# A change to a kernel

A Trainium2 kernel in raw Bass. Each change is traced through the code before it is run; then its result is given, and at the end why.

## The inputs

From the reference program:

~~~python
D_MODEL = 1024
BATCH = 1
SEQ = 256
DEPTH = 2
GRID_W = 64
CTX_LEN = 256
EPS = 1e-6
POOL_WIDTH = 512
POOL_WINDOWS = (2, 4, 8, 16)
POOL_GROUP = POOL_WIDTH // len(POOL_WINDOWS)
HY_WIDTH = 512
HY_EMB = 33
HY_BANDS = (HY_EMB - 1) // 2
HY_FILTER_HIDDEN = 64
MLA_HEADS = 8
QK_NOPE = 64
QK_ROPE = 32
QK_DIM = QK_NOPE + QK_ROPE
V_HEAD = 64
Q_LORA = 384
KV_LORA = 256
MLA_SCALE = QK_DIM ** -0.5
ROPE_BASE = 10000.0
Q_BLOCK = 128
D_FF = 4 * D_MODEL
N_BRANCH = 3
N_MOD = 6
OFF_POOL = 0
OFF_HY = OFF_POOL + POOL_WIDTH
OFF_Q = OFF_HY + 3 * HY_WIDTH
OFF_KV = OFF_Q + Q_LORA
OFF_GATE = OFF_KV + KV_LORA + QK_ROPE
D_IN = OFF_GATE + N_BRANCH * D_MODEL
kernel_name = 'hybrid_pool_hyena_mla_prefix_dit'
~~~

The reference program's inputs, by name, type and shape:

~~~text
x: float32 [1, 256, 1024]
c: float32 [1, 1024]
ctx: float32 [1, 256, 1024]
c_ctx: float32 [1024]
w_mod: float32 [2, 1024, 6144]
b_mod: float32 [2, 6144]
norm1_g: float32 [2, 1024]
norm2_g: float32 [2, 1024]
w_in: float32 [2, 1024, 5792]
pool_w: float32 [2, 4, 128, 128]
pool_scale: float32 [2, 512]
pool_out: float32 [2, 512, 1024]
hy_conv_w: float32 [2, 3, 1536]
hy_conv_b: float32 [2, 1536]
hy_f_w1: float32 [2, 33, 64]
hy_f_b1: float32 [2, 64]
hy_f_freq1: float32 [2, 64]
hy_f_w2: float32 [2, 64, 64]
hy_f_b2: float32 [2, 64]
hy_f_freq2: float32 [2, 64]
hy_f_w3: float32 [2, 64, 1024]
hy_decay: float32 [2, 2, 512]
hy_bias: float32 [2, 512]
hy_out: float32 [2, 512, 1024]
q_norm_g: float32 [2, 384]
w_uq: float32 [2, 384, 768]
kv_norm_g: float32 [2, 256]
w_ukv: float32 [2, 256, 1024]
w_o: float32 [2, 512, 1024]
w_out: float32 [2, 1024, 1024]
w_ff1: float32 [2, 1024, 4096]
w_ff2: float32 [2, 4096, 1024]
final_g: float32 [1024]
~~~

## The kernel

This version passes the check below. Parts that the changes do not touch are left out, as marked.

~~~python
import numpy as np
import concourse.bass as bass
from concourse import mybir
from contextlib import ExitStack
D = 1024
KB = D // 128
GATE_PARTS = {"c0": 0, "c1": 4, "a0": 0, "a1": 2, "a2": 4, "b0": 0, "b1": 3, "b2": 6}
B_PARTS = ("b0", "b1", "b2")
SEQ = 256
CTX = 256
T = SEQ + CTX
DEPTH = 2
EPS = 1e-6
POOL_WINDOWS = (2, 4, 8, 16)
HY = 512
HYB = HY // 128
# ... lines 17 to 19 left out
NOPE = 64
ROPE = 32
QK = NOPE + ROPE
VH = 64
QL = 384
QB = QL // 128
KVL = 256
# ... lines 27 to 30 left out
OFF_HY = 512
OFF_Q = OFF_HY + 3 * HY
OFF_KV = OFF_Q + QL
OFF_GATE = OFF_KV + KVL + ROPE
VECTORS = 6
GROUPS = DEPTH * VECTORS
SLOTS = 4
AHEAD = 3
MOD_FIRST = 2 * KB
PAIR_SLOTS = 4
WAVE = 4
WAVE_BANKS = (2, 3, 0, 1)
MOD_SLOTS = 2
MOD_COLS = D // 4
PAD = 8
NFREQ = 2 * SEQ // 2
SHIFT = 48
ROOM = 64
def _phases():
    out = []
# ... lines 51 to 57 stand in the diff
            ("uq", "MMM"), ("ukv", "MM"), ("gate_c1", "MMMM"),
            ("wo", with_mods("MMmmMMmm")),
            ("pool", with_mods("MMmmMMmm")),
            ("gate_a0", with_mods("MMmm")), ("gate_a1", with_mods("MMmm")), ("pool_w", "M"),
# ... lines 62 to 70 stand in the diff
BANKS_OF = {"wo": 2, "pool_out": 2, "hy_out": 2, "ff2a": 0.5, "ff2b": 0.5, "uq": 2, "ukv": 4, "pool_w": 4}
class Phase:
    def __init__(self, layer, name, pattern, g0, act0, dve0, part0):
        self.layer, self.name = layer, name
        self.g0, self.act0, self.dve0, self.part0 = g0, act0, dve0, part0
        self.per_unit = max(1, BANKS_OF.get(name, 1))
        self.mains = pattern.count("M")
# ... lines 78 to 86 stand in the diff
        j = -1
        for kind in pattern:
            if kind == "M":
                j += 1
                order.append(("main", p.g0 + j))
# ... lines 92 to 102 stand in the diff
        if name in BY_ACT:
            act += p.results
        else:
# ... lines 106 to 111 stand in the diff
    for kind, i in order:
        if kind == "main":
# ... lines 114 to 126 stand in the diff
_COLS, _AT = {}, 0
for _name, _n in [("c", 2 * KB), ("gain", 4 * KB * 2), ("final_g", KB), ("pool_scale", DEPTH * 4),
                  ("conv_w", DEPTH * 3 * 3 * HYB), ("conv_b", DEPTH * 3 * HYB), ("hy_bias", DEPTH * HYB),
                  ("q_g", DEPTH * QB), ("kv_g", DEPTH * KVB), ("b_mod", GROUPS * KB * 2),
                  ("f_b", 2), ("f_freq", 2), ("neg_t", 2), ("not_first", 2), ("eps", 1)]:
    _COLS[_name] = (_AT, _n)
# ... lines 133 to 143 left out
def backbone(nc, x_in, units_in, pairs_in, mod_units_in, params_in, consts_in, fwd_in, inv_in, counts_in, emb_in, f_w12_in,
# ... lines 145 to 147 left out
    ctx = ExitStack()
    with ctx:
        def alloc(scope, name, shape, dt=F):
            return scope.enter_context(nc.sbuf_tensor(name, [128, *shape], dt))
        def by_layer(scope, name, blocks, shifts):
            room = alloc(scope, name, (blocks * T + ROOM,), R)
            return [room[:, at:at + blocks * T].rearrange("p (k t) -> p k t", t=T) for at in shifts]
        def sem(name):
            return ctx.enter_context(nc.semaphore(name))
        def sems(name, n=DEPTH):
            return [sem(f"{name}_{i}") for i in range(n)]
# ... lines 159 to 169 left out
        mods = alloc(ctx, "mods", (GROUPS, KB, 2))
        mod_rows = alloc(ctx, "mod_rows", (MOD_COLS,))
        mod_ring = alloc(ctx, "mod_ring", (MOD_SLOTS, 1024))
# ... lines 173 to 176 left out
        f_rl1 = alloc(ctx, "f_rl1", (DEPTH, HYB))
        f_bias = alloc(ctx, "f_bias", (DEPTH, HYB))
        def param(name, *shape):
            at, n = _COLS[name]
            v = params[:, at:at + n]
# ... lines 182 to 189 left out
        conv_w = param("conv_w", DEPTH, 3, 3 * HYB)
        conv_b = param("conv_b", DEPTH, 3 * HYB)
        hy_bias = param("hy_bias", DEPTH, HYB)
        q_g = param("q_g", DEPTH, QB)
        kv_g = param("kv_g", DEPTH, KVB)
        b_mod = param("b_mod", GROUPS, KB, 2)
# ... lines 196 to 201 left out
        KBYTE = 256
        alloc(ctx, "pad", (32,))
        with ExitStack() as s:
            lat_sq = alloc(s, "lat_sq", (QB + KVB, T))
            alloc(s, "pad_a1", (6 * KBYTE,))
# ... lines 207 to 222 left out
            f_even = [alloc(s, "f_even", (2, HY)), mod_ring[:, 0, :].rearrange("p (a b) -> p a b", b=HY)]
            f_odd = [alloc(s, "f_odd", (2, HY)), mod_ring[:, 1, :].rearrange("p (a b) -> p a b", b=HY)]
            filt0 = alloc(s, "filt0", (FILT,))
            decay = alloc(s, "decay", (2 * HY,))
        with ExitStack() as s:
            pairs_0 = alloc(s, "pairs_0", (2, KB, 256))
            alloc(s, "pad_p", (16 * KBYTE,))
            pairs_1 = alloc(s, "pairs_1", (KB, 256))
        pair_slots = [pairs_0[:, 0, :, :], pairs_0[:, 1, :, :], pairs_1[:, :, :],
                      mod_ring[:, :, :].rearrange("p a b -> p (a b)").rearrange("p (k c) -> p k c", c=256)]
        with ExitStack() as s:
            alloc(s, "pad_n", (16 * KBYTE,))
            normed = alloc(s, "normed", (KB, T))
        with ExitStack() as s:
            alloc(s, "pad_r", (40 * KBYTE,))
            q_pe = alloc(s, "q_pe", (2, T))
            k_pe = alloc(s, "k_pe", (T,))
        with ExitStack() as s:
# ... lines 241 to 251 left out
        with ExitStack() as s:
            alloc(s, "pad_c", (16 * KBYTE,))
            y = alloc(s, "y", (KB, T))
            alloc(s, "pad_d", (16 * KBYTE + 2 * ROOM,))
# ... lines 256 to 261 left out
        with ExitStack() as s:
            alloc(s, "pad_e", (32 * KBYTE,))
            z_t = alloc(s, "z_t", (T // 128, HY))
            alloc(s, "pad_f", (4 * KBYTE + 2 * ROOM,))
            spec_tmp = alloc(s, "spec_tmp", (2, HY))
            x0 = alloc(s, "x0", (HYB, T))
            z = alloc(s, "z", (HYB, T))
# ... lines 269 to 272 left out
            conv_v = sq[:, 0, :]
            mixh_of, mixl_of = ([v.rearrange("p a b -> p (a b)").rearrange("p (s c t) -> p s c t", s=2, t=SEQ) for v in at]
                                for at in (fh_of, fl_of))
            mix = sq[:, :, :].rearrange("p a b -> p (a b)").rearrange("p (c t) -> p c t", t=SEQ)
        with ExitStack() as s:
            hid_h_of = by_layer(s, "hid_h", 16, (0, SHIFT))
# ... lines 279 to 284 stand in the diff
        params_in_s, consts_in_s, h_in_s = sem("params_loaded"), sem("consts_loaded"), sems("h_loaded", 4)
        sine_in_s, f_w3_in_s, ftab_in_s = sem("sine_inputs_loaded"), sem("f_w3_loaded"), sem("ftab_loaded")
        decay_in_s = sems("decay_loaded")
        unit_loaded = sems("unit_loaded", SLOTS)
        hi_ready, lo_ready = sem("weight_hi_ready"), sem("weight_lo_ready")
        unit_done = sem("unit_multiplied")
        part_done = sem("part_multiplied")
        act_bank_free = sem("act_bank_free")
        dve_bank_free = sem("dve_bank_free")
        pair_loaded = sems("pair_loaded", PAIR_SLOTS)
        pair_done, pair_copied, pair_turned = sem("pair_multiplied"), sem("pair_rows_copied"), sem("pair_rows_turned")
        pair_added, pair_ready = sem("pair_added"), sem("pair_ready")
# ... lines 297 to 302 stand in the diff
        mod_ready = sem("mod_ready")
        silu_sig, silu_clear, silu_ready = (sem(n) for n in ("silu_sig", "silu_clear", "silu_ready"))
        h_squared, squares_added, sumsq_ready = sem("h_squared"), sem("squares_added"), sem("sumsq_ready")
        last_squared = sem("last_block_squared")
        std_ready, rstd_ready = sem("std_ready"), sem("rstd_ready")
        normed_dve, normed_pool = sem("normed_by_vector"), sem("normed_by_gpsimd")
        x_hi, x_split = sem("x_hi_ready"), sem("x_split")
        dve_step = sem("dve_step")
        pool_step = sem("pool_step")
        act_step = sem("act_step")
        f_pre, f_arg_ready, f_sin = sem("f_pre"), sem("f_arg_ready"), sem("f_sin")
        f_env, f_parts, f_abs, f_summed = (sem(n) for n in ("f_env", "f_parts", "f_abs", "f_summed"))
        f_saved = [sems("f_saved_0", 5), sems("f_saved_1", 1) * 5]
        f_taps, f_weighted, f_l1, f_l1_ready = sem("f_taps"), sem("f_weighted"), sem("f_l1"), sem("f_l1_ready")
        f_spec, f_copied = sem("f_spec"), sem("f_copied")
        lat_sq_ready = sems("lat_sq_ready")
        lat_sumsq, lat_std, lat_rstd = sems("lat_sumsq"), sems("lat_std"), sems("lat_rstd")
        kpe_rotated, kpe_ready, kpe_spread = sem("kpe_rotated"), sem("kpe_ready"), sems("kpe_spread")
# ... lines 321 to 327 stand in the diff
        pads_clear, pool_hi = sems("pads_clear"), sems("pool_hi")
        tables_loaded, conv_mid, zv_ready, z_transposed, z_copied = (sems(n) for n in ("tables_loaded", "conv_mid", "zv_ready", "z_transposed", "z_copied"))
        z_spec, z_cross, spec_ready, conv_done, hy_mixed, hy_hi, hy_ready = (sems(n) for n in ("z_spec", "z_cross", "spec_ready", "conv_done", "hy_mixed", "hy_hi", "hy_ready"))
        spec_tmp_ready = sems("spec_tmp_ready")
        relu2_ready, hid_hi, hid_ready = sem("relu2_ready"), sem("hid_hi"), sem("hid_ready")
        out_stored = sem("out_stored")
        def streams(layer):
            return [(0, slice(0, SEQ)), (1, slice(SEQ, T))] if layer == 0 else [(0, slice(0, SEQ))]
        def drained(layer, name, count=None):
# ... lines 337 to 344 stand in the diff
            engine.wait_ge(mod_ready, count - MOD_FIRST // KB)
        def unit_width(g):
            return UNIT_WIDTHS.get(g, 1024)
        def wait_result(engine, p, j, i):
            if i == p.per_unit - 1:
                engine.wait_ge(unit_done, p.g0 + j + 1)
# ... lines 351 to 365 left out
        def await_normed(engine, v, m):
            if v < 2 * DEPTH:
                engine.wait_ge(normed_dve, KB * v + m + 1)
            elif m in BY_POOL:
                engine.wait_ge(normed_pool, BY_POOL.index(m) + 1)
# ... lines 371 to 378 left out
        def _(sp):
            sp.dma_start(params[:, :], params_in).then_inc(params_in_s, 16)
            for c in range(4):
                sp.dma_start(h[:, 2 * c:2 * c + 2, :], x_in[:, 2 * c:2 * c + 2, :]).then_inc(h_in_s[c], 16)
            for kind, i in LOADS:
                if kind == "main":
                    if i >= SLOTS:
                        sp.wait_ge(lo_ready, i - SLOTS + 1)
                    n = unit_width(i)
                    sp.dma_start(raw[:, i % SLOTS, 0:n], units_in[i, :, 0:n]).then_inc(unit_loaded[i % SLOTS], 16)
                elif kind == "pair":
                    if i >= PAIR_SLOTS:
# ... lines 391 to 398 stand in the diff
                    sp.dma_start(buffer, mod_units_in[i - MOD_FIRST]).then_inc(loaded, 16)
            for m in BY_POOL[-1], KB - 2:
                await_normed(sp, 2 * DEPTH, m)
            sp.dma_start(out, h[:, :, 0:SEQ]).then_inc(out_stored, 16)
            sp.wait_ge(out_stored, 16)
        @block.gpsimd
        def _(pool):
# ... lines 406 to 474 left out
            for layer in range(DEPTH):
# ... lines 476 to 482 left out
                pool.wait_ge(o_ready[layer], HEADS // 2 * ns)
# ... lines 484 to 488 left out
                for g, w in enumerate(POOL_WINDOWS):
# ... lines 490 to 499 left out
                    at = PAD - w // 2
                    mean = sums[:, (g + 1) % 2, 0:ns, 0:SEQ]
                    chained(pool.tensor_tensor(mean, src[:, :, at:at + SEQ], counts[:, g, 0:ns, :], ALU.mult))
# ... lines 503 to 518 left out
                add_branch(layer, "hy_out")
                squares(2 * layer + 1, layer, "w_out")
                squares(2 * layer + 2, layer, "ff2b")
# ... lines 522 to 524 left out
        def _(act):
# ... lines 526 to 530 left out
            def split(g):
                if g >= UNITS:
                    return
                if g >= SLOTS:
                    act.wait_ge(unit_done, g - SLOTS + 1)
                act.wait_ge(unit_loaded[g % SLOTS], 16 * (g // SLOTS + 1))
# ... lines 537 to 545 stand in the diff
            def hi_copy(dst, src, wait, value, signal):
                act.wait_ge(wait, value)
                act.activation(dst, src, ACT.Copy).then_inc(signal, 1)
            def std(v):
                n = NORM_T[v]
                if v:
                    act.wait_ge(dve_bank_free, drained((v - 1) // 2, "w_out" if v % 2 else "ff2b"))
                    act.wait_ge(squares_added, added_before(v + 1))
# ... lines 554 to 577 left out
            def gates(layer, b):
                p = PHASES[layer, "gate_" + b]
                n = width(layer)
                m0 = GATE_PARTS[b]
                for j in range(p.mains):
                    split(p.g0 + j + AHEAD)
                    act.wait_ge(unit_done, p.g0 + j + 1)
                    act.activation(sig[:, m0 + j, 0:n], ps[:, (p.act0 + j) % 2, 0:n], ACT.Sigmoid).then_inc(act_bank_free, 1)
                    mod_events(p, j)
            def straight(layer, name):
                p = PHASES[layer, name]
                for j in range(p.mains):
                    split(p.g0 + j + AHEAD)
                    yield j, p
                    mod_events(p, j)
# ... lines 593 to 628 left out
            for g in range(2, WAVE):
                split(g)
            for m in range(KB):
# ... lines 632 to 637 left out
                elif m == 1:
                    filter_envelope(0)
                elif m == 4:
# ... lines 641 to 645 left out
            split(WAVE)
# ... lines 647 to 649 left out
            split(WAVE + 1)
# ... lines 651 to 653 left out
            split(WAVE + 2)
            filter_copy(0, 3)
            split(WAVE + 3)
            lat_square(0, 4, 2 + (PHASES[0, "kv"].dve0 + 1) % 2, 4, T)
            filter_copy(0, 4)
            filter_absolutes(1)
            split(2 * WAVE)
            for i in range(5):
                filter_copy(1, i)
            for layer in range(DEPTH):
                n = width(layer)
                ns = n // SEQ
                if layer:
                    i = 0
                    for name, nt in (("q", n), ("kv", T)):
                        for j, p in straight(layer, name):
                            lat_square(layer, i, 2 + (p.dve0 + j) % 2, p.g0 + j, nt)
                            i += 1
                    for _ in straight(layer, "kpe"):
# ... lines 673 to 680 left out
                for name in ("uq", "ukv"):
                    for _ in straight(layer, name):
# ... lines 683 to 698 left out
                for jb, (hd, s) in enumerate(jobs):
# ... lines 700 to 702 left out
                    if jb >= 3:
                        act.wait_ge(pv_done[layer], (jb - 1) // 2)
                    for half in range(2 if jobs[jb][1] == 0 else 1):
                        act.activation(probs_t[jb % 3][:, 2 * half:2 * half + 2, :],
                                       ps[:, 6 + half, :].rearrange("p (k q) -> p k q", q=SEQ), ACT.Copy).then_inc(pt_act[layer], 1)
                for _ in straight(layer, "wo"):
                    pass
                for j, p in straight(layer, "pool"):
                    act.wait_ge(unit_done, p.g0 + j + 1)
# ... lines 712 to 725 left out
                for _ in straight(layer, "pool_out"):
                    pass
                for j, p in straight(layer, "hy"):
                    third, i = divmod(j, HYB)
                    act.wait_ge(unit_done, p.g0 + j + 1)
# ... lines 731 to 740 left out
                for s, b in enumerate(B_PARTS):
                    gates(layer, b)
                    if s < ns:
                        for c in range(HYB):
                            hi_copy(mixh_of[layer][:, s, c, :], mix[:, c, :], hy_mixed[layer], HYB * s + c + 1, hy_hi[layer])
                def y_hi_copy(m):
                    hi_copy(xh_of[layer][:, m, 0:n], y[:, m, 0:n], y_added[layer], KB + m + 1, y_hi[layer])
                for j, p in straight(layer, "hy_out"):
# ... lines 749 to 753 left out
                for _ in straight(layer, "w_out"):
                    pass
                norm(2 * layer + 1)
                for half in "ab":
# ... lines 758 to 761 left out
                    for j, p in straight(layer, "ff1" + half):
                        act.wait_ge(unit_done, p.g0 + j + 1)
# ... lines 764 to 768 left out
                    for _ in straight(layer, "ff2" + half):
# ... lines 770 to 772 left out
        def _(dve):
# ... lines 774 to 784 left out
            def mod_events(p, j):
                for what, v in p.after[j]:
                    if what == "turn":
                        add_mod(v)
            def add_mod(v):
                dve.wait_ge(mod_turned, v + 1 - MOD_FIRST // KB)
# ... lines 791 to 793 left out
            def loop(layer, name, drain=None):
                p = PHASES[layer, name]
                for j in range(p.mains):
                    split(p.g0 + j + AHEAD)
                    if drain is not None:
                        drain(p, j)
                    mod_events(p, j)
            def straight(layer, name):
                p = PHASES[layer, name]
                first_bank = 0 if name in BY_ACT else 2
                r0 = p.act0 if name in BY_ACT else p.dve0
                for j in range(p.mains):
                    split(p.g0 + j + AHEAD)
# ... lines 807 to 809 left out
                    mod_events(p, j)
# ... lines 811 to 908 left out
            for layer in range(DEPTH):
# ... lines 910 to 916 left out
                if layer == 0:
# ... lines 918 to 920 left out
                    latent(WAVE, 2 + (PHASES[0, "kv"].dve0 + 1) % 2)
                    filter_l1(0)
                    split(2 * WAVE)
                    dve.wait_ge(unit_done, PHASES[0, "kpe"].g0 + 1)
                    dve.tensor_copy(k_pe_raw[0:ROPE, :], ps[0:ROPE, 2 + PHASES[0, "kpe"].dve0 % 2, :]).then_inc(dve_bank_free, 1)
                    filter_l1(1)
                else:
                    i = 0
                    for name in ("q", "kv"):
                        for _, _, _, bank in straight(layer, name):
                            latent(i, bank)
                            i += 1
                    for _, _, _, bank in straight(layer, "kpe"):
# ... lines 934 to 951 left out
                for j, i, _, bank in straight(layer, "uq"):
# ... lines 953 to 960 left out
                for j, i, _, bank in straight(layer, "ukv"):
# ... lines 962 to 998 left out
                def outputs(jb):
                    hd, s = jobs[jb]
                    if hd % 2:
                        pair = jb // 2
                        dve.wait_ge(pv_done[layer], pair + 1)
# ... lines 1004 to 1006 left out
                        dve.tensor_tensor(fl_of[layer][:, hd // 2, t], src, fh_of[layer][:, hd // 2, t].bitcast(F), ALU.subtract)\
                           .then_inc(o_ready[layer], 1)
# ... lines 1009 to 1020 left out
                def branch_out(name, b):
                    first = {"c": 0, "a": 0, "b": KB}[b]
                    for j, i, p, bank in straight(layer, name):
                        m = 2 * j + i
                        dve.wait_ge(act_bank_free, gate_drained(layer, b, m))
                        if b != "c" and first + m >= 2:
                            dve.wait_ge(y_added[layer], first + m - 1)
# ... lines 1028 to 1038 left out
                for _ in straight(layer, "pool"):
# ... lines 1040 to 1046 left out
                for _, g, _, bank in straight(layer, "pool_w"):
# ... lines 1048 to 1052 left out
                def hy_unit(third, i):
                    p = PHASES[layer, "hy"]
                    j = third * HYB + i
                    split(p.g0 + j + AHEAD)
# ... lines 1057 to 1066 left out
                    mod_events(p, j)
                for third in range(3):
                    for i in range(HYB):
# ... lines 1070 to 1073 left out
                def spectra_product(s):
                    dve.wait_ge(z_spec[layer], 4 * (s + 1))
                    if s:
                        dve.wait_ge(conv_done[layer], HYB * s)
# ... lines 1078 to 1085 left out
                def mixed(s):
                    t = slice(s * SEQ, (s + 1) * SEQ)
                    def lo(c):
                        dve.wait_ge(hy_hi[layer], HYB * s + c + 1)
                        dve.tensor_tensor(mixl_of[layer][:, s, c, :], mix[:, c, :], mixh_of[layer][:, s, c, :].bitcast(F), ALU.subtract).then_inc(hy_ready[layer], 1)
                    if s:
                        dve.wait_ge(hy_ready[layer], HYB * s)
                    for c in range(HYB):
                        dve.wait_ge(conv_done[layer], HYB * s + c // 2 * 2 + 2)
                        chained(dve.scalar_tensor_tensor(mix[:, c, :], z[:, c, t], f_bias[:, layer, c:c + 1],
                                                         ps[:, 2 + c // 2, c % 2 * SEQ:(c % 2 + 1) * SEQ], ALU.mult, ALU.add))
                        dve.scalar_tensor_tensor(mix[:, c, :], mix[:, c, :], f_rl1[:, layer, c:c + 1], x0[:, c, t],
                                                 ALU.mult, ALU.mult).then_inc(hy_mixed[layer], 1)
                        if c:
                            lo(c - 1)
                    lo(HYB - 1)
                for s, b in enumerate(B_PARTS):
# ... lines 1103 to 1107 left out
                branch_out("hy_out", "b")
                def residual(gate):
                    def drain(p, j, m):
                        bank = 2 + (p.dve0 + m) % 2
                        dve.wait_ge(unit_done, p.g0 + j + 1)
# ... lines 1113 to 1125 left out
                vectors_ready(dve, VECTORS * layer + 3)
                loop(layer, "w_out", each_unit(residual(VECTORS * layer + 2)))
                norm(2 * layer + 1)
                for half in "ab":
                    r0 = 16 * (2 * layer + (half == "b"))
                    def square(p, j, r0=r0):
                        dve.wait_ge(hid_ready, r0 + j + 1)
# ... lines 1133 to 1137 left out
                        if j == p.mains - 1:
                            hidden_lo(j)
                    def hidden_lo(i, r0=r0):
                        dve.wait_ge(hid_hi, r0 + i + 1)
                        dve.tensor_tensor(hid_l_of[layer][:, i, 0:n], relu2[:, i % 2, 0:n],
                                          hid_h_of[layer][:, i, 0:n].bitcast(F), ALU.subtract).then_inc(hid_ready, 1)
                    if layer == 0 and half == "a":
                        dve.memset(small[:, 2:3], 0.0).then_inc(hid_ready, 2)
                        dve.memset(small[:, 3:4], 0.0).then_inc(relu2_ready, 2)
                    loop(layer, "ff1" + half, square)
                    vectors_ready(dve, VECTORS * layer + 6)
# ... lines 1149 to 1154 left out
        def _(pe):
            def three(dst, w_h, w_l, m_h, m_l, first, last):
                pe.matmul(dst, w_h, m_h, start=first, stop=False)
                pe.matmul(dst, w_h, m_l, start=False, stop=False)
                return pe.matmul(dst, w_l, m_h, start=False, stop=last)
            def cols(slot, at, n=128):
                return wh[:, slot, at:at + n], wl[:, slot, at:at + n]
            def blocks(dst, slot, mh, ml, n, k0=0, count=KB, first=True, last=True, at=0, ready=None):
                for k in range(count):
                    if ready:
                        pe.wait_ge(ready[0], ready[1] + k + 1)
                    if any(mh is v for v in mixh_of):
# ... lines 1167 to 1169 left out
                    mm = three(dst, *cols(slot, at + 128 * k), *moving, first and k == 0, last and k == count - 1)
                return mm
            def mod_unit(i):
                v, k = divmod(i, KB)
                if k == 0 and v >= 4:
                    vectors_ready(pe, v - 1)
# ... lines 1176 to 1179 left out
                                   buffer[:, j * MOD_COLS:(j + 1) * MOD_COLS], start=k == 0, stop=k == KB - 1)
                mm.then_inc(mod_done, 1)
            def turn_mod(v):
                pe.wait_ge(mod_copied, v + 1 - MOD_FIRST // KB)
                for b in range(2):
                    mm = pe.matmul(ps[:, mod_bank(v), MOD_COLS + 8 * b:MOD_COLS + 8 * b + 8], mod_rows[:, b * 128:(b + 1) * 128],
# ... lines 1186 to 1195 stand in the diff
                if m >= 2:
                    pe.wait_ge(pair_added, m - 1)
                for r in range(2):
                    for j in range(4):
                        mm = pe.matmul(ps[32 * j:32 * j + 32, 4 + m % 2, 0:256], silu_wide[:, 4 * r + j, :],
                                       pair_slots[m % PAIR_SLOTS][:, 4 * r + j, :], start=r == 0, stop=r == 1)
# ... lines 1202 to 1208 left out
            def wave_step(layer, k, units, n, ready):
                pe.wait_ge(ready[0], ready[1] + k + 1)
                for g, bank in units:
# ... lines 1212 to 1216 left out
            def wave(layer, units, n, ready):
                for k in range(KB):
                    wave_step(layer, k, units, n, ready)
            def loop(layer, name, main, j0=0):
                p = PHASES[layer, name]
                for j in range(j0, p.mains):
                    pe.wait_ge(lo_ready, p.g0 + j + 1)
                    main(p, j)
                    mod_events(p, j)
            def straight(layer, name):
                p = PHASES[layer, name]
                for j in range(p.mains):
                    pe.wait_ge(lo_ready, p.g0 + j + 1)
                    yield j, p, (p.g0 + j) % SLOTS
                    mod_events(p, j)
# ... lines 1232 to 1245 left out
            def gates(layer, b):
                n = width(layer)
                def main(p, j):
                    bank = act_bank(p, j)
                    blocks(ps[:, bank, 0:n], (p.g0 + j) % SLOTS, xh_of[layer], xl_of[layer], n).then_inc(unit_done, 1)
                loop(layer, "gate_" + b, main)
# ... lines 1252 to 1260 left out
            def filter_spectrum(f, i):
                part, at = [(f_even[f], 0), (f_even[f], 128), (f_odd[f], 2 * NFREQ), (f_odd[f], NFREQ + 128),
# ... lines 1263 to 1268 left out
                for tb in range(2):
                    mm = pe.matmul(ps[:, 7 - o % 2, :], ftab0[:, tb, at:at + 128], part[:, tb, :], start=tb == 0, stop=tb == 1)
                mm.then_inc(f_spec, 1)
            def filter_l1(f):
# ... lines 1273 to 1275 left out
                for c in range(HYB):
                    mm = pe.matmul(ps[:, 5, 64 + HYB * f + c:65 + HYB * f + c], envelope[:, f, 0, c * 128:(c + 1) * 128], ones[:, 0:1],
# ... lines 1278 to 1282 left out
            def warm(count):
                for _ in range(count):
# ... lines 1285 to 1300 left out
            first = [(g, WAVE_BANKS[g]) for g in range(WAVE)]
            for m in range(KB):
                if m + 1 < KB:
                    turn_pair(m + 1)
                wave_step(0, m, first, T, (x_split, 0))
# ... lines 1306 to 1314 left out
            def first_kv():
                p = PHASES[0, "kv"]
                pe.wait_ge(lo_ready, p.g0 + 2)
                bank = dve_bank(p, 1)
                blocks(ps[:, bank, :], (p.g0 + 1) % SLOTS, xh_of[0], xl_of[0], T).then_inc(unit_done, 1)
            def key_pe(layer):
                for j, p, slot in straight(layer, "kpe"):
                    bank = dve_bank(p, j)
                    for k in range(KB):
                        mm = three(ps[0:ROPE, bank, :], *cols(slot, k * ROPE, ROPE), xh_of[layer][:, k, :], xl_of[layer][:, k, :], k == 0, k == KB - 1)
# ... lines 1325 to 1338 left out
            pe.wait_ge(f_copied, 5 * DEPTH)
            pe.wait_ge(dve_bank_free, drained(0, "kv"))
            for layer in range(DEPTH):
                n = width(layer)
                ns = n // SEQ
                if layer:
                    p = PHASES[layer, "q"]
                    wave(layer, [(p.g0 + j, dve_bank(p, j)) for j in range(2)], n, (x_split, 2 * KB * layer))
                    mod_events(p, 0)
                    pe.wait_ge(lo_ready, p.g0 + 3)
                    bank = dve_bank(p, 2)
                    blocks(ps[:, bank, 0:n], (p.g0 + 2) % SLOTS, xh_of[layer], xl_of[layer], n).then_inc(unit_done, 1)
                    for j, p, slot in straight(layer, "kv"):
# ... lines 1352 to 1358 stand in the diff
                        mm = pe.matmul(ps[:, bank, 0:nt], ones, lat_sq[:, first + k, 0:nt], start=k == 0, stop=k == count - 1)
                    mm.then_inc(lat_sumsq[layer], 1)
                for tb in range(T // 128):
                    for k in range(KVB):
                        mm = pe.matmul(ps[:, 7, tb:tb + 1], lat_sq[:, QB + k, tb * 128:(tb + 1) * 128], ones[:, 0:1],
                                       start=k == 0, stop=k == KVB - 1)
# ... lines 1365 to 1369 left out
                for j, p, slot in straight(layer, "uq"):
                    for i in range(2):
                        bank = dve_bank(p, 2 * j + i)
                        blocks(ps[:, bank, 0:n], slot, cqh, cql, n, count=QB, at=i * QL).then_inc((part_done, unit_done)[i], 1)
# ... lines 1374 to 1379 left out
                for j, p, slot in straight(layer, "ukv"):
                    for i in range(4):
                        bank = dve_bank(p, 4 * j + i)
                        if j == 0:
                            mm = blocks(ps[:, bank, :], slot, ckh, ckl, T, count=KVB, at=i * KVL)
                        else:
                            t = slice(128 * i, 128 * i + 128)
                            for k in range(KVB):
                                w_h, w_l = cols(slot, k * 512, 512)
# ... lines 1389 to 1401 left out
                def transposes(jb):
                    keys = T if jobs[jb][1] == 0 else CTX
                    pe.wait_ge(probs_ready[layer], 2 * jb + 2)
                    if jb:
                        pe.wait_ge(pt_act[layer], copies(jb))
                    for kb in range(keys // 128):
                        for qb in range(2):
                            at = (kb % 2) * SEQ + qb * 128
                            mm = pe.transpose(ps[:, 6 + kb // 2, at:at + 128], probs[:, 2 * (jb % 2) + qb, kb * 128:(kb + 1) * 128], ident)
                    mm.then_inc(transposed[layer], 1)
                def weighted_values(pair):
# ... lines 1413 to 1415 left out
                    if pair >= 2:
                        pe.wait_ge(o_ready[layer], pair - 1)
                    pe.wait_ge(pt_act[layer], copies(jb + 1))
# ... lines 1419 to 1423 left out
                    mm.then_inc(pv_done[layer], 1)
                def copies(jb):
                    return 2 * min(jb, HEADS) + max(jb - HEADS, 0)
                pe.wait_ge(q_ready, layer + 1)
                if ns == 2:
                    pe.wait_ge(q_ctx_ready, HEADS)
# ... lines 1430 to 1436 stand in the diff
                for jb in range(len(jobs)):
                    if jb + 2 < len(jobs):
                        scores(jb + 2)
                    transposes(jb)
                    if jb >= 2 and jb % 2 == 0:
                        weighted_values(jb // 2 - 1)
                weighted_values(len(jobs) // 2 - 1)
                def branch_out(name, ready, before):
                    mh, ml = (mixh_of[layer], mixl_of[layer]) if name == "hy_out" else (fh_of[layer], fl_of[layer])
                    for j, p, slot in straight(layer, name):
                        for i in range(2):
                            bank = dve_bank(p, 2 * j + i)
                            blocks(ps[:, bank, 0:n], slot, mh, ml, n, count=4, at=512 * i,
                                   ready=None if j + i else (ready, before)).then_inc((part_done, unit_done)[i], 1)
                branch_out("wo", o_ready[layer], HEADS // 2 * (ns - 1))
                for j, p, slot in straight(layer, "pool"):
                    bank = act_bank(p, j)
                    blocks(ps[:, bank, 0:n], slot, xh_of[layer], xl_of[layer], n).then_inc(unit_done, 1)
                gates(layer, "a0")
                gates(layer, "a1")
                for j, p, slot in straight(layer, "pool_w"):
                    for g in range(4):
                        pe.wait_ge(u_split[layer], g + 1)
                        bank = dve_bank(p, g)
                        three(ps[:, bank, 0:n], *cols(slot, 128 * g), uh[:, g, 0:n], ul[:, g, 0:n], True, True)\
# ... lines 1462 to 1464 left out
                def hy_main(p, j):
                    bank = dve_bank(p, j)
                    blocks(ps[:, bank, 0:n], (p.g0 + j) % SLOTS, xh_of[layer], xl_of[layer], n).then_inc(unit_done, 1)
                loop(layer, "hy", hy_main)
                pe.wait_ge(zv_ready[layer], HYB)
                for tb in range(2 * ns):
                    if tb >= 2:
                        pe.wait_ge(z_copied[layer], tb - 1)
                    for c in range(HYB):
                        mm = pe.transpose(ps[:, 6 + tb % 2, c * 128:(c + 1) * 128], z[:, c, tb * 128:(tb + 1) * 128], ident)
# ... lines 1475 to 1481 stand in the diff
                        pe.wait_ge(spec_tmp_ready[layer], 4 * s)
                        pe.wait_ge(z_cross[layer], 4 * s)
                    for i, at in enumerate((0, 128, NFREQ, NFREQ + 128)):
                        for tb in range(2):
                            mm = pe.matmul(ps[:, 4 + i, :], ftab[:, tb, at:at + 128], z_t[:, 2 * s + tb, :],
                                           start=tb == 0, stop=tb == 1)
                        mm.then_inc(z_spec[layer], 1)
                def inverse(s):
                    pe.wait_ge(spec_ready[layer], 4 * s + 4)
                    if s:
                        pe.wait_ge(hy_mixed[layer], HYB * s)
                    for c in range(HYB):
# ... lines 1494 to 1497 left out
                for s, b in enumerate(B_PARTS):
# ... lines 1499 to 1503 left out
                pe.wait_ge(hy_mixed[layer], HYB * ns)
                branch_out("hy_out", hy_ready[layer], HYB * (ns - 1))
                def out_main(p, j):
                    bank = dve_bank(p, j)
                    blocks(ps[:, bank, 0:n], (p.g0 + j) % SLOTS, xh_of[layer], xl_of[layer], n,
# ... lines 1509 to 1514 stand in the diff
                        blocks(ps[:, bank, 0:n], (p.g0 + j) % SLOTS, xh_of[layer], xl_of[layer], n).then_inc(unit_done, 1)
                    if half == "a":
                        p = PHASES[layer, "ff1a"]
                        wave(layer, [(p.g0 + j, act_bank(p, j)) for j in range(2)], n, (x_split, KB * (2 * layer + 1)))
                        mod_events(p, 0)
                        mod_events(p, 1)
                    loop(layer, "ff1" + half, up, 2 if half == "a" else 0)
                    def down(p, j):
                        before = 2 + 16 * (2 * layer + (half == "b")) + 8 * j
                        if j % 2 == 0:
                            bank = dve_bank(p, j // 2)
                        else:
                            bank = 2 + (p.dve0 + j // 2) % 2
                        blocks(ps[:, bank, 0:n], (p.g0 + j) % SLOTS, hid_h_of[layer], hid_l_of[layer], n, k0=8 * (j % 2),
# ... lines 1529 to 1534 stand in the diff
        v = a.reshape(k // 128, 128, m // cols, cols).transpose(2, 1, 0, 3)
        return v.reshape(m // cols, 128, k // 128 * cols)
    def padded(a):
        return np.concatenate([a, np.zeros((*a.shape[:2], 1024 - a.shape[2]), a.dtype)], axis=2) if a.shape[2] < 1024 else a
    out = []
    for (layer, name), p in PHASES.items():
        w_in = w["w_in"][layer]
        def columns(at, n):
            return split_k(w_in[:, at:at + n], 128)
# ... lines 1544 to 1546 left out
        if name == "q":
            mains = columns(OFF_Q, QL)
        elif name == "kv":
            mains = columns(OFF_KV, KVL)
        elif name == "kpe":
            mains = padded(split_k(w_in[:, OFF_KV + KVL:OFF_GATE], ROPE))
        elif name.startswith("gate_"):
            mains = columns(OFF_GATE + "abc".index(name[5]) * D, D)[GATE_PARTS[name[5:]]:]
        elif name == "uq":
# ... lines 1556 to 1558 left out
            mains = padded(v)
        elif name == "ukv":
            u = w["w_ukv"][layer].reshape(KVL, HEADS, NOPE + VH)
            k = split_k(u[:, :, :NOPE].reshape(KVL, -1), 128).transpose(1, 0, 2).reshape(1, 128, 1024)
            mains = np.concatenate([k, split_k(u[:, :, NOPE:].reshape(KVL, -1), 512)])
        elif name in ("wo", "pool_out", "hy_out"):
            mains = pairs(w[{"wo": "w_o"}.get(name, name)][layer])
        elif name == "pool":
            mains = columns(0, OFF_HY)
        elif name == "pool_w":
            mains = padded(w["pool_w"][layer].transpose(1, 0, 2).reshape(1, 128, 512))
        elif name == "hy":
            x0, x1, v = (columns(OFF_HY + i * HY, HY) for i in range(3))
            mains = np.concatenate([x1, v, x0])
        elif name == "w_out":
            mains = split_k(w["w_out"][layer], 128)
        elif name.startswith("ff1"):
            mains = split_k(w["w_ff1"][layer], 128)["ab".index(name[-1]) * 16:][:16]
        elif name.startswith("ff2"):
            rows = w["w_ff2"][layer].reshape(2, 2, 1024, D)["ab".index(name[-1])]
            v = np.stack([split_k(r, 128) for r in rows], axis=1)
            mains = v.reshape(16, 128, 1024)
        out.extend(mains[:p.mains])
    return np.stack(out)
def _mod_units(w):
    return w["w_mod"].reshape(DEPTH, KB, 128, VECTORS, D).transpose(0, 3, 1, 2, 4).reshape(-1, 128, D)[MOD_FIRST:]
def _pairs(w):
    first = w["w_mod"][0, :, :2 * D].reshape(KB, 128, 2, KB, 128)
    return first.transpose(3, 1, 0, 2, 4).reshape(KB, 128, KB, 256)
def _params(w):
# ... lines 1589 to 1609 left out
    for name, (at, n) in _COLS.items():
        out[:, at:at + n] = cols[name]
    return out
def _tables():
# ... lines 1614 to 1633 left out
    turn = 2 * np.pi * (t * k % n) / n
    c, s = np.cos(turn), -np.sin(turn)
    nyquist = (-1.0) ** np.arange(SEQ)
    s_ny = s.copy()
    s_ny[:, 0] = nyquist
    c_ny = c[:, :128].copy()
# ... lines 1640 to 1645 left out
    at = np.arange(SEQ)
    per = [np.minimum(at + w // 2, SEQ) - np.maximum(at - w // 2, 0) for w in POOL_WINDOWS]
# ... lines 1648 to 1654 left out
def kernel(**inputs):
# ... lines 1656 to 1665 left out
    arrays = {
        "x": tokens.T.reshape(KB, 128, T).transpose(1, 0, 2),
        "units": _units(w),
# ... lines 1669 to 1678 left out
    args = [nc.dram_tensor(k, v.shape, mybir.dt.float32, kind="ExternalInput").ap() for k, v in arrays.items()]
    scratch = nc.dram_tensor("filters", (DEPTH, 128, FILT), mybir.dt.float32, kind="Internal").ap()
    out = nc.dram_tensor("out", (128, KB, SEQ), mybir.dt.float32, kind="ExternalOutput").ap()
# ... lines 1682 to 1684 left out
~~~

## The check

Each version is built for the chip and then run in the instruction-level simulator with its race detector on. The run must end, and the outputs must be finite and agree with the reference within bounds. A version can fail by a data race, a semaphore race, a deadlock, NaN or inf, wrong values, a read of memory that it has not written, or a refusal by the build. The simulator fills memory that was never written with NaN and refuses most reads of bytes that still belong to an earlier tile.

## Change 1, to the kernel above

~~~diff
--- before.py
+++ after.py
@@ -51,7 +51,7 @@
     for layer in range(DEPTH):
         first = layer == 0
         def with_mods(pattern):
-            return pattern if first else pattern.replace("m", "")
+            return pattern if first else pattern.replace("m", "").replace("t", "")
         out += [(layer, *p) for p in [
             ("q", "MMM"), ("kv", "MM"), ("kpe", "M"),
             ("gate_c0", "MMMM"),
@@ -62,9 +62,9 @@
             ("gate_a2", with_mods("MMmmMMmm")), ("pool_out", "MMMM"),
             ("hy", with_mods("MMmmMMmmMMmmMMmmMMMM")), ("gate_b0", "MMM"), ("gate_b1", "MMM"), ("gate_b2", "MM"),
             ("hy_out", "MMMM"),
-            ("w_out", with_mods("MMmmMMmmMMmmMMmm")),
-            ("ff1a", with_mods("MMmmMMmmMMMmmMMMmmMMMmmMMMmm")), ("ff2a", with_mods("MMmmMMmmMMMmmMMMmmMMMmmMMMmm")),
-            ("ff1b", with_mods("MMmmMMmmMMMmmMMMmmMMMmmMMMmm")), ("ff2b", with_mods("MMmmMMmmMMMmmMMMmmMMMmmMMMmm")),
+            ("w_out", "MMMMMMMM" + ("mmmm" + 7 * "t" if first else "mmm" + 5 * "t")),
+            ("ff1a", with_mods("MMMMMMmmMMmmMMmmMMmmMM")), ("ff2a", with_mods("MMMMmmMMmmMMmmMMmmMMmmMM")),
+            ("ff1b", with_mods("MMMMmmMMmmMMmmMMmmMMmmMM")), ("ff2b", with_mods("MM" * 8 + "mmmm" + 5 * "t")),
         ]]
     return out
 BY_ACT = (*("gate_" + b for b in GATE_PARTS), "pool", "ff1a", "ff1b")
@@ -78,9 +78,10 @@
         self.parts = (self.per_unit - 1) * self.mains
         self.results = int(self.mains * BANKS_OF.get(name, 1))
         self.after = [[] for _ in range(self.mains)]
+        self.tail = []
 def plan():
     out, g, act, dve, part = {}, 0, 0, 0, 0
-    mod, turn, order = MOD_FIRST, None, []
+    mod, copy, turn, order = MOD_FIRST, None, None, []
     for layer, name, pattern in _phases():
         p = Phase(layer, name, pattern, g, act, dve, part)
         out[layer, name] = p
@@ -92,11 +93,18 @@
                 if turn is not None:
                     p.after[j].append(("turn", turn))
                     turn = None
+                if copy is not None:
+                    p.after[j].append(("copy", copy))
+                    turn, copy = copy, None
             else:
-                p.after[j].append(("unit", mod))
+                (p.tail if kind == "t" else p.after[j]).append(("unit", mod))
                 order.append(("unit", mod))
                 if mod % KB == KB - 1:
-                    turn = mod // KB
+                    if kind == "t":
+                        copy = mod // KB
+                    else:
+                        p.after[j].append(("copy", mod // KB))
+                        turn = mod // KB
                 mod += 1
         g += p.mains
         part += p.parts
@@ -106,6 +114,10 @@
             dve += p.results
     assert mod == KB * GROUPS and turn is None
     return out, g, order
+def gap_units(layer, name, count):
+    p = PHASES[layer, name]
+    units = [i for what, i in p.after[-1] + p.tail if what == "unit"]
+    return units[-count:]
 def load_order(order):
     at = {what: place for place, what in enumerate(order)}
     keys = []
@@ -114,13 +126,23 @@
             before = i - SLOTS - AHEAD
             key = at["main", before] + 0.25 if before >= 0 else -1.0 + i / 1000
         else:
-            key = at["unit", i - MOD_SLOTS] if i >= MOD_FIRST + MOD_SLOTS else at["main", 4 * WAVE]
+            if i in GAP_SLOTS:
+                layer, name, _ = GAP_SLOTS[i]
+                key = at["main", PHASES[layer, GAP_FREE[name]].g0 + 1] + 0.3
+            else:
+                r = RING.index(i)
+                key = at["unit", RING[r - MOD_SLOTS]] if r >= MOD_SLOTS else at["main", 4 * WAVE]
         keys.append((key, len(keys), kind, i))
     loads = [(kind, i) for _, _, kind, i in sorted(keys)]
     first = [("pair", 0), ("main", 0), ("main", 1), ("pair", 1), ("main", 2), ("main", 3), ("pair", 2), ("pair", 3),
              ("pair", 4), ("pair", 5), ("main", 4), ("pair", 6), ("pair", 7), ("main", 5)]
     return first + [load for load in loads if load not in first]
 PHASES, UNITS, ORDER = plan()
+GAP_FREE = {"w_out": "hy_out", "ff2b": "ff2b"}
+GAP_SLOTS = {i: (layer, name, slot) for layer, name, count in ((0, "w_out", 9), (0, "ff2b", 7), (1, "w_out", 8))
+             for slot, i in enumerate(gap_units(layer, name, count))}
+GAP_COUNTS = {(0, "w_out"): 9, (0, "ff2b"): 16, (1, "w_out"): 24}
+RING = [i for kind, i in ORDER if kind == "unit" and i not in GAP_SLOTS]
 UNIT_WIDTHS = {PHASES[layer, name].g0 + j: n for layer in range(DEPTH) for name, n in (("kpe", KB * ROPE), ("uq", 2 * QL), ("pool_w", 512))
                for j in range(PHASES[layer, name].mains)}
 LOADS = load_order(ORDER)
@@ -279,6 +301,12 @@
             hid_l_of = by_layer(s, "hid_l", 16, (0, SHIFT))
             relu = alloc(s, "relu", (2, T))
             relu2 = alloc(s, "relu2", (2, T))
+        with ExitStack() as s:
+            alloc(s, "pad_g", (48 * KBYTE + 2 * ROOM,))
+            gap_w_out = alloc(s, "gap_w_out", (9, 1024))
+        with ExitStack() as s:
+            alloc(s, "pad_h", (64 * KBYTE + 2 * ROOM,))
+            gap_ff2b = alloc(s, "gap_ff2b", (7, 1024))
         S_BANKS = (4, 5, 2, 3)
         neg_max, row_sum = small[:, 8:12], small[:, 12:16]
         ps = ctx.enter_context(nc.psum_tensor("ps", [128, 8, 512], F))
@@ -297,6 +325,7 @@
         x_squared, x_full = sem("x_squared"), sem("x_full_ready")
         x_paired_pool, x_paired_dve = sem("x_paired_by_gpsimd"), sem("x_paired_by_vector")
         mod_loaded = sems("mod_unit_loaded", MOD_SLOTS)
+        gap_loaded = sem("gap_units_loaded")
         mod_done = sem("mod_unit_multiplied")
         mod_copied = sem("mod_rows_copied")
         mod_turned = sem("mod_rows_turned")
@@ -321,7 +350,7 @@
         q_ctx_ready = sem("q_ctx_ready")
         qpe_rotated, q_ready = sem("qpe_rotated"), sem("q_ready")
         scores_ready, max_ready, exp_done, probs_ready = (sems(n) for n in ("scores_ready", "max_ready", "exp_done", "probs_ready"))
-        transposed, pt_act, pt_dve, pv_done, o_ready = (sems(n) for n in ("transposed", "pt_act", "pt_dve", "pv_done", "o_ready"))
+        transposed, pt_act, pv_done, o_ready = (sems(n) for n in ("transposed", "pt_act", "pv_done", "o_ready"))
         y_added = sems("y_added")
         y_hi, y_split = sems("y_hi"), sems("y_split")
         counts_loaded, pool_mean, u_hi, u_split = (sems(n) for n in ("counts_loaded", "pool_mean", "u_hi", "u_split"))
@@ -337,8 +366,11 @@
             p = PHASES[layer, name]
             return 2 + (p.act0 if name in BY_ACT else p.dve0) + (p.results if count is None else count)
         def mod_slot(i):
-            slot = (i - MOD_FIRST) % MOD_SLOTS
-            return mod_ring[:, slot, :], mod_loaded[slot], 16 * ((i - MOD_FIRST) // MOD_SLOTS + 1)
+            if i in GAP_SLOTS:
+                layer, name, slot = GAP_SLOTS[i]
+                return {"w_out": gap_w_out, "ff2b": gap_ff2b}[name][:, slot, :], gap_loaded, 16 * GAP_COUNTS[layer, name]
+            r = RING.index(i)
+            return mod_ring[:, r % MOD_SLOTS, :], mod_loaded[r % MOD_SLOTS], 16 * (r // MOD_SLOTS + 1)
         def mod_bank(v):
             return 4 + v % 2
         def vectors_ready(engine, count):
@@ -391,8 +423,14 @@
                         sp.wait_ge(pair_done, i - PAIR_SLOTS + 1)
                     sp.dma_start(pair_slots[i % PAIR_SLOTS], pairs_in[i]).then_inc(pair_loaded[i % PAIR_SLOTS], 16)
                 else:
-                    if i >= MOD_FIRST + MOD_SLOTS:
-                        sp.wait_ge(mod_done, i - MOD_FIRST - MOD_SLOTS + 1)
+                    if i in GAP_SLOTS:
+                        layer, name, slot = GAP_SLOTS[i]
+                        if slot == 0 and name == "w_out":
+                            sp.wait_ge(hy_mixed[layer], HYB * (DEPTH - layer))
+                        elif slot == 0:
+                            sp.wait_ge(hid_ready, 2 + 16 * (2 * layer + 2))
+                    elif RING.index(i) >= MOD_SLOTS:
+                        sp.wait_ge(mod_done, RING[RING.index(i) - MOD_SLOTS] - MOD_FIRST + 1)
                     else:
                         sp.wait_ge(f_spec, 5 * DEPTH)
                     buffer, loaded, _ = mod_slot(i)
@@ -537,9 +575,9 @@
                 n = unit_width(g)
                 act.activation(wh[:, g % SLOTS, 0:n], raw[:, g % SLOTS, 0:n], ACT.Copy).then_inc(hi_ready, 1)
             def mod_events(p, j):
-                for what, i in p.after[j]:
-                    if what == "unit" and i % KB == KB - 1:
-                        copy_mod(i // KB)
+                for what, v in p.after[j]:
+                    if what == "copy":
+                        copy_mod(v)
             def copy_mod(v):
                 act.wait_ge(mod_done, KB * (v + 1) - MOD_FIRST)
                 act.activation(mod_rows[:, :], ps[:, mod_bank(v), 0:MOD_COLS], ACT.Copy).then_inc(mod_copied, 1)
@@ -1186,10 +1224,10 @@
                                    pick, start=True, stop=True)
                 mm.then_inc(mod_turned, 1)
             def mod_events(p, j):
-                for what, i in p.after[j]:
+                for what, i in p.after[j] if j < p.mains else p.tail:
                     if what == "turn":
                         turn_mod(i)
-                    else:
+                    elif what == "unit":
                         mod_unit(i)
             def pair(m):
                 pe.wait_ge(pair_loaded[m % PAIR_SLOTS], 16 * (m // PAIR_SLOTS + 1))
@@ -1352,7 +1390,7 @@
                         bank = dve_bank(p, j)
                         blocks(ps[:, bank, :], slot, xh_of[layer], xl_of[layer], T).then_inc(unit_done, 1)
                     key_pe(layer)
-                    vectors_ready(pe, GROUPS)
+                    vectors_ready(pe, GROUPS - 1)
                 for first, count, bank, nt in ((0, QB, 4, n), (QB, KVB, 5, T)):
                     pe.wait_ge(lat_sq_ready[layer], first + count)
                     for k in range(count):
@@ -1430,7 +1468,7 @@
                 pe.wait_ge(kpe_spread[layer], HEADS)
                 pe.wait_ge(act_bank_free, drained(layer, "gate_c1"))
                 if layer:
-                    vectors_ready(pe, GROUPS)
+                    vectors_ready(pe, GROUPS - 1)
                 pe.wait_ge(dve_bank_free, drained(layer, "ukv"))
                 scores(0)
                 scores(1)
@@ -1475,7 +1513,7 @@
                     mm.then_inc(z_transposed[layer], 1)
                 pe.wait_ge(z_copied[layer], 2 * ns)
                 pe.wait_ge(tables_loaded[layer], 48)
-                vectors_ready(pe, GROUPS if layer else MOD_FIRST // KB + 3)
+                vectors_ready(pe, GROUPS - 1 if layer else MOD_FIRST // KB + 3)
                 pe.wait_ge(dve_bank_free, drained(layer, "hy"))
                 def transform(s):
                     if s:
@@ -1509,6 +1547,7 @@
                            ready=None if j else (y_split[layer], 0)).then_inc(unit_done, 1)
                 loop(layer, "w_out", out_main)
                 rms(2 * layer + 1)
+                mod_events(PHASES[layer, "w_out"], KB)
                 for half in "ab":
                     def up(p, j):
                         bank = act_bank(p, j)
@@ -1529,6 +1568,8 @@
                                first=j % 2 == 0, last=j % 2 == 1, ready=(hid_ready, before) if j < 2 else None).then_inc(unit_done, 1)
                     loop(layer, "ff2" + half, down)
                 rms(2 * layer + 2)
+                if layer == 0:
+                    mod_events(PHASES[layer, "ff2b"], 2 * KB)
 def _units(w):
     def split_k(a, cols):
         k, m = a.shape
~~~

### Trace

1. Hunks in order.
- `with_mods` also strips `t`.
- The `w_out` and four `ff` patterns change. `w_out` becomes 8 M plus `mmmm` and 7 `t` (layer 0), or `mmm` and 5 `t` (layer 1). `ff2b` becomes 16 M plus `mmmm` and 5 `t` in layer 0.
- `Phase.tail` is new. `plan()` gains `copy`, and copies become events in `after[j]` too.
- `gap_units`, `GAP_FREE`, `GAP_SLOTS`, `GAP_COUNTS` and `RING` are new; `load_order` keys use `GAP_SLOTS`, `GAP_FREE` and `RING`.
- SBUF `gap_w_out` (9,1024) and `gap_ff2b` (7,1024) alias old space; semaphore `gap_loaded` is new; `pt_dve` goes.
- `mod_slot` and the SP waits change.
- ACT's `mod_events` acts on "copy". PE's takes the tail when `j >= p.mains`.
- Three `vectors_ready(pe, GROUPS)` become `GROUPS - 1`.
- PE calls the tails after `rms(2 * layer + 1)` and, in layer 0, after `rms(2 * layer + 2)`.

2. Unit numbering. `MOD_FIRST` is 16 and `KB * GROUPS` is 96, so 80 units must be planned. Before `w_out`, layer 0 has 4 (wo) + 4 (pool) + 2 + 2 (gate_a0, a1) + 4 (gate_a2) + 8 (hy) = 24, units 16 to 39. `w_out` takes 11, units 40 to 50. Layer 1 takes 8 in `w_out`, which `assert mod == KB * GROUPS` pins to units 88 to 95. Layer 0 `ff2b` takes 9, so units 79 to 87. The three other `ff` phases must supply 51 to 78, 28 units. The build goes on only if they do.

3. Are the gap counts right? `gap_units(0,"w_out",9)` gives 42 to 50, `(0,"ff2b",7)` gives 81 to 87, `(1,"w_out",8)` gives 88 to 95. Cumulative 9, 16, 24 equals `GAP_COUNTS`. A wait for 144, 256 or 384 needs every DMA of its group and all before it. The ff2b group is held by `hid_ready` 34, far past the first group's consumption, so each wait names a full total and not a partial one.

4. Space and aliases. With KBYTE 256 floats, `hid_h` is 8256 floats, 33,024 bytes, and `hid_l` the same, ending at 66,048. `relu` starts there and `relu2` ends at 74,240. `gap_w_out` starts at 48·1024+512 = 49,664 and ends at 86,528. `gap_ff2b` runs from 66,048 to 94,720. For the second, `hid_ready` ≥ 2+16·2 = 34 follows the last `hidden_lo`, which reads `relu2`, so the hidden temporaries are free. For the first, `hy_mixed` ≥ 8 (layer 0) or 4 (layer 1) follows the reads of `x0` (49,664 to 57,856) and `z` (57,856 to 66,048). Where `sq` and `fh_of` lie is left out, so nothing is claimed of them. ACT writes `relu` only after `unit_done` of ff1a, and PE issues that after the `w_out` tail.

5. Does SP block itself on these waits? The w_out gap key is `at["main", hy_out.g0 + 1] + 0.3`. Main i has key at main i−7 plus 0.25, so mains through hy_out.g0+8 are queued earlier. `hy_mixed` needs only phases before hy_out and, in layer 0, the split of main hy_out.g0. The ff2b key similarly leaves ff2b.g0+8 queued before the wait on ff1b's results, and those need mains before that. No cycle here.

6. Vector 5 by hand. Unit 47 ends it as a `t`, so `copy = 5`. At ff1a j=0 the plan appends ("copy",5) and sets `turn = 5`; at j=1 it appends ("turn",5). PE runs `mod_events(p, 0)` and `mod_events(p, 1)` after the ff1a wave. ACT's copy comes at its j=0, with no need of the turn. This one is served. Its accumulation in bank 5 stays open over `rms(1)`, whose bank is left out; the Trainium skill says a `first_mm` clears the whole bank's bits in the written quadrants, so that stays an unseen point.

7. Now the end of layer 0. In ff2b all 16 M precede the units. Unit 79 (79 % 8 = 7) is an `m`: `after[15]` gets ("unit",79), ("copy",9), and `turn = 9`. Units 80, 81, 82 follow; 83 to 87 go to `tail`. Unit 87 (87 % 8 = 7) is a `t`, so `copy = 10`. The next M is phase (1,"q"), pattern "MMM", j=0. There `turn` is appended first, giving ("turn",9), then ("copy",10), and `turn` becomes 10. At j=1 the plan appends ("turn",10). So q has `after[0] = [turn 9, copy 10]`, `after[1] = [turn 10]`, `after[2] = []`.

8. Who executes q.after[1] on PE? The layer 1 code does not use `straight` for q. It prints `wave(layer, [(p.g0 + j, dve_bank(p, j)) for j in range(2)], ...)`, then only `mod_events(p, 0)`, then `pe.wait_ge(lo_ready, p.g0 + 3)`, the block for unit 2, and `for j, p, slot in straight(layer, "kv")`. These lines are contiguous and no hunk touches them. The old plan put its one pending turn in `after[0]`, so that call sufficed. The new ("turn",10) is never issued: `turn_mod(10)` is absent from PE's stream.

9. Could another place issue it? The new calls are `mod_events(PHASES[0,"w_out"], KB)`, the layer 1 equivalent, and `mod_events(PHASES[0,"ff2b"], 2 * KB)`; each has j ≥ mains, selects `p.tail`, and tails hold only units. kv calls its own `after`. The event belongs to q alone.

10. Values at the wait. PE has turned vectors 2 to 9, eight increments of `mod_turned`. DVE reaches layer 1 `straight(layer, "q")`, and after j=1 its `mod_events` finds ("turn",10) and calls `add_mod(10)`: `dve.wait_ge(mod_turned, v + 1 - MOD_FIRST // KB)` = 9. Only 8 ever arrive first.

11. Does PE get on to vector 11's turn and so fill the count? DVE had issued `split` up to q.g0+4 before that wait, so PE runs q's third unit and both kv units if their banks are free. kpe is q.g0+5 and needs `lo_ready` q.g0+6, from `split(q.g0+5)` at DVE's j=2, after the blocked wait. PE stops by kpe. Past it stands `vectors_ready(pe, GROUPS - 1)`, also needing vector 10. The turn of 11 lies much later, in ff1a. The stop is permanent.

12. Remaining places. PE `elif what == "unit"` skips copies correctly. ACT's copy 10 waits `mod_done` ≥ 8·11−16 = 72, which equals units 16 to 87, all done by the tail. `GROUPS - 1` suits vector 11 arriving in layer 1. Removing `pt_dve` meets no printed use.

13. Weighing: the missing turn of vector 10 holds on every schedule and stops DVE in layer 1 q, then PE. The open group over rms and the unseen place of `sq` are only possible faults. The forecast is a hang.

Verdict before the run: it deadlocks (chance of passing: 4 in 100).

### Result

The version deadlocked.

~~~text
DeadlockException: Deadlock detected!
simulate(): machine quiescent with 27 timeline(s) still parked — deadlock:
  core 0 I-1955: parked on SemWait { wait: SyncWait { sync_type: semaphore, id: 251, ant_name: Some("relu2_ready"), wait_mode: sem_ge_imm, wait_value: Some(18), wait_reg: None }, receive_overhead_ns: 8 }
  core 0 I-334: parked on SemWait { wait: SyncWait { sync_type: semaphore, id: 116, ant_name: Some("weight_lo_ready"), wait_mode: sem_ge_imm, wait_value: Some(90), wait_reg: None }, receive_overhead_ns: 0 }
  core 0 I-3971: parked on SemWait { wait: SyncWait { sync_type: semaphore, id: 252, ant_name: Some("hid_hi"), wait_mode: sem_ge_imm, wait_value: Some(14), wait_reg: None }, receive_overhead_ns: 7 }
  core 0 I-8198: parked on SemWait { wait: SyncWait { sync_type: semaphore, id: 253, ant_name: Some("hid_ready"), wait_mode: sem_ge_imm, wait_value: Some(16), wait_reg: None }, receive_overhead_ns: 29 }
[cut]
~~~

## Trying a fix

Units 88, 79 and 10 are not yet in play: the printed part of the message stops in layer 0. DVE waits in `hidden_lo(13)` for `hid_hi` 14, PE at ff2a j=1, k=5 for `hid_ready` 2+8+5+1 = 16, SP for `weight_lo_ready` 90, ACT, likely in its left-out last copy, for `relu2_ready` 2+16 = 18. The change's ff1a string has 6+2+2+2+2 = 14 `M`, so squares end at 16. ff2a and ff1b also have 14; the kernel needs 16. Two `M` per string supply them without moving unit numbers. Steps 8 to 10 found a later stop: `mod_events(p, 1)` is missing in q. Beside it, `copy_mod(10)` could overwrite `mod_rows` before turn 9 reads them, since unit 87 now precedes that turn; ACT must wait for the previous turn.

~~~diff
--- before.py
+++ after.py
@@ -64,6 +64,6 @@
             ("hy_out", "MMMM"),
             ("w_out", "MMMMMMMM" + ("mmmm" + 7 * "t" if first else "mmm" + 5 * "t")),
-            ("ff1a", with_mods("MMMMMMmmMMmmMMmmMMmmMM")), ("ff2a", with_mods("MMMMmmMMmmMMmmMMmmMMmmMM")),
-            ("ff1b", with_mods("MMMMmmMMmmMMmmMMmmMMmmMM")), ("ff2b", with_mods("MM" * 8 + "mmmm" + 5 * "t")),
+            ("ff1a", with_mods("MMMMMMmmMMmmMMmmMMmmMMMM")), ("ff2a", with_mods("MMMMmmMMmmMMmmMMmmMMmmMMMM")),
+            ("ff1b", with_mods("MMMMmmMMmmMMmmMMmmMMmmMMMM")), ("ff2b", with_mods("MM" * 8 + "mmmm" + 5 * "t")),
         ]]
     return out
@@ -581,4 +581,6 @@
             def copy_mod(v):
                 act.wait_ge(mod_done, KB * (v + 1) - MOD_FIRST)
+                if v > MOD_FIRST // KB:
+                    act.wait_ge(mod_turned, v - MOD_FIRST // KB)
                 act.activation(mod_rows[:, :], ps[:, mod_bank(v), 0:MOD_COLS], ACT.Copy).then_inc(mod_copied, 1)
             def hi_copy(dst, src, wait, value, signal):
@@ -1384,4 +1386,5 @@
                     wave(layer, [(p.g0 + j, dve_bank(p, j)) for j in range(2)], n, (x_split, 2 * KB * layer))
                     mod_events(p, 0)
+                    mod_events(p, 1)
                     pe.wait_ge(lo_ready, p.g0 + 3)
                     bank = dve_bank(p, 2)
~~~

All three strings now hold 16 `M` and still 8, 10 and 10 `m`, so the gap slots and the assert keep their units. Turn 10 is issued after q's wave, and the new ACT wait needs only turn 9, which PE issues without ACT's copy 10. The risk left is in places not printed: the bank of `rms` beside an open vector, and whether `sq` or another live tile shares bytes with the gap buffers. Those keep the chance moderate. Chance of passing: 66 in 100.

The patched version passed the check.

The pass confirms that the 16 `M` per string clear the stop. It tests the q turn and ACT's wait only together; a chip run was not made. The patch cures the fault and keeps all the gap units. ACT's new wait adds order only at copy 10: the other copies already follow the previous turn through `mod_done`. "Units 88, 79 and 10" is wrong in one point: 88 and 79 are mod units, but 10 is a vector. The blame on ACT's left-out last copy is a guess.

## Why change 1 failed

A phase's `M` count must equal the block count that its semaphore arithmetic takes: `r0 = 16 * (2 * layer + (half == "b"))` and the PE's `before` fix it at 16 for `ff1a` and `ff1b`. `ff2a` also needs 16: two units, `j % 2`, for each of the `KB` output blocks. The old strings had 2+2+3·4 = 16. `out.extend(mains[:p.mains])` trims the weights to the shorter count, and the build raised no objection.

Two further rules come from the printed lines. Each turn in the plan needs a PE call that runs it; before the change q held at most one, in `after[0]`. And `mod_rows` is one buffer, so a copy must follow the previous turn's read. Before the change PE issued that turn ahead of the vector's last unit, and `mod_done` gave the order.

A chip would hang too on the first fault: these are unsatisfiable semaphore waits, which the Trainium skill's page on debugging hangs lists as a cause. Not run on a chip.

The trace in hindsight. The right outcome was reached by a wrong cause: the stop is in layer 0, from missing mains. Step 2 worked out that these phases must supply 28 mod units (they do), but it never counted their `M`.

False steps:
- Step 10, "DVE reaches layer 1", and step 13, "stops DVE in layer 1 q": DVE stops in `ff1a`.

Steps 3 to 5 name the wait for `hid_ready` 34 and its order rightly, and with 16 `M` in `ff1a` and `ff1b` there is no cycle. They take for granted that 34 is reached: 14+14 blocks and the opening 2 give only 30 in layer 0.

The missing turn of vector 10 in steps 7 to 11 follows from the code but was never reached. Step 12 checked copy 10 against `mod_done` alone and passed over turn 9, which reads the same `mod_rows`. Steps 4 and 6 left `sq` and the `rms` bank open; the pass reports no fault at either, and the printed lines still do not show where they lie.

To carry over. When a change rewrites pattern strings that set how many units a phase has, count each kind of letter, old against new, and check the counts against constants such as `16 *` in the semaphore waits before following the added events.
